# Splitting the group-A softmax handoff and the gate-row scans into finer steps, with new spacing for the B and C side work

A Trainium2 kernel in raw Bass, reviewed for correctness before it was run.

## The reference

~~~python
import math
import jax
import jax.numpy as jnp
from jax import lax
import numpy as np
D_MODEL = 1024
BATCH = 1
SEQ = 256
DEPTH = 2
DEC_BATCH = 1
DEC_SEQ = 512
PAST_LEN = 128
F32 = jnp.float32
NORM_EPS = 1e-6
HEAD_DIM = 64
ROT_DIM = HEAD_DIM // 4
ROPE_THETA = 500000.0
A_PATTERNS = ((128, 1), (512, 4), (2048, 16))
A_GROUPS = len(A_PATTERNS)
A_HEADS = 6
A_WIDTH = A_HEADS * HEAD_DIM
A_QKV = A_GROUPS * A_WIDTH
B_HEADS = 4
B_HEAD_DIM = 128
B_WIDTH = B_HEADS * B_HEAD_DIM
B_CONV = 3
B_CHUNK = 64
C_HEADS = 4
C_QK_DIM = HEAD_DIM
C_V_DIM = 2 * C_QK_DIM
C_QK_WIDTH = C_HEADS * 2 * C_QK_DIM
C_WIDTH = C_HEADS * C_V_DIM
C_QBLK = 128
N_BRANCH = 3
BRANCH_WIDTH = A_WIDTH + B_WIDTH + C_WIDTH
D_FF = -(-8 * D_MODEL // (3 * 256)) * 256
IN_SPLITS = (A_QKV, A_QKV, A_QKV, B_WIDTH, B_WIDTH, B_WIDTH, 4 * B_HEADS,
             C_QK_WIDTH, C_QK_WIDTH, C_WIDTH, N_BRANCH * D_MODEL)
IN_COLS = sum(IN_SPLITS)
IN_OFFSETS = tuple(int(v) for v in np.cumsum(IN_SPLITS)[:-1])
kernel_name = "hybrid_dilated_mlstm_diffattn_encoder"
def rms_norm(x, g):
    xf = x.astype(F32)
    y = xf * lax.rsqrt(jnp.mean(xf * xf, axis=-1, keepdims=True) + NORM_EPS)
    return (y * g.astype(F32)).astype(x.dtype)
def rotary_tables(seq, dtype):
    inv = ROPE_THETA ** (-jnp.arange(0, ROT_DIM, 2, dtype=F32) / ROT_DIM)
    ang = jnp.arange(seq, dtype=F32)[:, None] * inv[None, :]
    return jnp.cos(ang).astype(dtype), jnp.sin(ang).astype(dtype)
def partial_rotary(x, cos, sin):
    extra = x.ndim - 3
    c = cos.reshape(cos.shape[0], *([1] * extra), cos.shape[1])
    s = sin.reshape(sin.shape[0], *([1] * extra), sin.shape[1])
    half = ROT_DIM // 2
    x1, x2, xp = x[..., :half], x[..., half:ROT_DIM], x[..., ROT_DIM:]
    return jnp.concatenate([x1 * c - x2 * s, x2 * c + x1 * s, xp], axis=-1)
def dilated_window_attention(q, k, v, dilation, half):
    Bn, S, H, Dh = q.shape
    L = S // dilation
    nb = -(-L // half)
    Lp = nb * half
    def to_strided(t):
        return t.reshape(Bn, L, dilation, H, Dh).transpose(0, 2, 3, 1, 4)
    qs, ks, vs = to_strided(q), to_strided(k), to_strided(v)
    qb = jnp.pad(qs, ((0, 0), (0, 0), (0, 0), (0, Lp - L), (0, 0))).reshape(Bn, dilation, H, nb, half, Dh)
    pad_kv = ((0, 0), (0, 0), (0, 0), (half, Lp - L + half), (0, 0))
    kp, vp = jnp.pad(ks, pad_kv), jnp.pad(vs, pad_kv)
    def windows(t):
        return jnp.concatenate(
            [t[:, :, :, j * half:j * half + Lp].reshape(Bn, dilation, H, nb, half, Dh) for j in range(3)], axis=4)
    kw, vw = windows(kp), windows(vp)
    s = jnp.einsum('brhnqd,brhnkd->brhnqk', qb, kw).astype(F32) * (1.0 / math.sqrt(Dh))
    qpos = jnp.arange(nb)[:, None, None] * half + jnp.arange(half)[None, :, None]
    kpos = jnp.arange(nb)[:, None, None] * half + jnp.arange(3 * half)[None, None, :] - half
    mask = (kpos >= 0) & (kpos < L) & (jnp.abs(qpos - kpos) <= half)
    s = jnp.where(mask, s, -1e30)
    mx = jnp.max(s, axis=-1, keepdims=True)
    p = jnp.exp(s - mx)
    den = jnp.sum(p, axis=-1, keepdims=True)
    o = jnp.einsum('brhnqk,brhnkd->brhnqd', (p / den).astype(v.dtype), vw)
    lse = (mx + jnp.log(den))[..., 0]
    o = o.reshape(Bn, dilation, H, Lp, Dh)[:, :, :, :L].transpose(0, 3, 1, 2, 4).reshape(Bn, S, H, Dh)
    lse = lse.reshape(Bn, dilation, H, Lp)[:, :, :, :L].transpose(0, 3, 1, 2).reshape(Bn, S, H)
    return o, lse
def mlstm_chunkwise(q, k, v, log_i, log_f):
    Bn, H, S, Dh = q.shape
    L = B_CHUNK
    nc = S // L
    def chunks(t):
        return jnp.moveaxis(t.astype(F32).reshape(Bn, H, nc, L, *t.shape[3:]), 2, 0)
    xs = (chunks(q), chunks(k), chunks(v), chunks(log_i), chunks(log_f))
    tri = jnp.tril(jnp.ones((L, L), dtype=bool))
    def step(carry, inp):
        C, n, m = carry
        qt, kt, vt, li, lf = inp
        b = jnp.cumsum(lf, axis=-1)
        b_last = b[..., -1]
        logD = jnp.where(tri, b[..., :, None] - b[..., None, :] + li[..., None, :], -jnp.inf)
        inter = b + m[..., None]
        m_t = jnp.maximum(inter, jnp.max(logD, axis=-1))
        sc = jnp.einsum('bhtd,bhsd->bhts', qt, kt) * jnp.exp(logD - m_t[..., None])
        w_inter = jnp.exp(inter - m_t)
        num = w_inter[..., None] * jnp.einsum('bhtd,bhde->bhte', qt, C) + jnp.einsum('bhts,bhse->bhte', sc, vt)
        den = w_inter * jnp.einsum('bhtd,bhd->bht', qt, n) + jnp.sum(sc, axis=-1)
        h = num / jnp.maximum(jnp.abs(den), jnp.exp(-m_t))[..., None]
        g = b_last[..., None] - b + li
        m_new = jnp.maximum(b_last + m, jnp.max(g, axis=-1))
        decay = jnp.exp(b_last + m - m_new)
        wk = jnp.exp(g - m_new[..., None])[..., None] * kt
        C_new = decay[..., None, None] * C + jnp.einsum('bhsd,bhse->bhde', wk, vt)
        n_new = decay[..., None] * n + jnp.sum(wk, axis=2)
        return (C_new, n_new, m_new), h
    init = (jnp.zeros((Bn, H, Dh, Dh), F32), jnp.zeros((Bn, H, Dh), F32), jnp.zeros((Bn, H), F32))
    _, hs = lax.scan(step, init, xs)
    return jnp.moveaxis(hs, 0, 2).reshape(Bn, H, S, Dh)
def diff_attention(q, k, v, lam):
    Bn, S, H, _, dk = q.shape
    dv = v.shape[-1]
    nq = S // C_QBLK
    qb = jnp.moveaxis(q.reshape(Bn, nq, C_QBLK, H, 2, dk), 1, 0)
    scale = 1.0 / math.sqrt(dk)
    def block(qblk):
        s = jnp.einsum('bqhmd,bkhmd->bhmqk', qblk, k).astype(F32) * scale
        p = jax.nn.softmax(s, axis=-1)
        a = p[:, :, 0] - lam * p[:, :, 1]
        return jnp.einsum('bhqk,bkhe->bqhe', a.astype(v.dtype), v)
    o = lax.map(block, qb)
    return jnp.moveaxis(o, 0, 1).reshape(Bn, S, H, dv)
def encoder_layer(x, layer_idx, norm1_g, w_in, a_qn_g, a_kn_g, b_conv_w, b_conv_b, b_wq, b_wk, b_gate_bias,
                  b_hn_g, c_qn_g, c_kn_g, c_lambda, c_hn_g, w_branch, w_out, norm2_g, w_ffn_in, w_ffn_out):
    Bn, S, _ = x.shape
    dt = x.dtype
    cos, sin = rotary_tables(S, dt)
    xn = rms_norm(x, norm1_g)
    proj = xn @ w_in
    (a_q, a_k, a_v, b_c, b_v, b_o, b_g, c_q, c_k, c_v, gate_pre) = jnp.split(proj, IN_OFFSETS, axis=-1)
    shp = (Bn, S, A_GROUPS, A_HEADS, HEAD_DIM)
    qa = partial_rotary(rms_norm(a_q.reshape(shp), a_qn_g), cos, sin)
    ka = partial_rotary(rms_norm(a_k.reshape(shp), a_kn_g), cos, sin)
    va = a_v.reshape(shp)
    outs, lses = [], []
    for g, (window, dil) in enumerate(A_PATTERNS):
        o_g, l_g = dilated_window_attention(qa[:, :, g], ka[:, :, g], va[:, :, g], dil, window // (2 * dil))
        outs.append(o_g)
        lses.append(l_g)
    alpha = jax.nn.softmax(jnp.stack(lses, axis=0), axis=0)
    o_a = jnp.sum(alpha[..., None] * jnp.stack(outs, axis=0).astype(F32), axis=0).astype(dt)
    o_a = o_a.reshape(Bn, S, A_WIDTH)
    pad = B_CONV // 2
    cp = jnp.pad(b_c, ((0, 0), (pad, pad), (0, 0)))
    conv = b_conv_b
    for j in range(B_CONV):
        conv = conv + cp[:, j:j + S] * b_conv_w[j]
    u = jax.nn.silu(conv).reshape(Bn, S, B_HEADS, B_HEAD_DIM)
    qb = jnp.einsum('bshd,hde->bhse', u, b_wq)
    kb = jnp.einsum('bshd,hde->bhse', u, b_wk) * (1.0 / math.sqrt(B_HEAD_DIM))
    vb = b_v.reshape(Bn, S, B_HEADS, B_HEAD_DIM).transpose(0, 2, 1, 3)
    gts = (b_g.astype(F32).reshape(Bn, S, 4, B_HEADS) + b_gate_bias.astype(F32)).transpose(2, 0, 3, 1)
    h_fwd = mlstm_chunkwise(qb, kb, vb, gts[0], jax.nn.log_sigmoid(gts[1]))
    flip = lambda t: jnp.flip(t, axis=2)
    h_bwd = flip(mlstm_chunkwise(flip(qb), flip(kb), flip(vb), flip(gts[2]), jax.nn.log_sigmoid(flip(gts[3]))))
    hb = (h_fwd + h_bwd).transpose(0, 2, 1, 3)
    hb = rms_norm(hb, b_hn_g.reshape(B_HEADS, B_HEAD_DIM)).astype(dt)
    o_b = jax.nn.sigmoid(b_o) * hb.reshape(Bn, S, B_WIDTH)
    cshp = (Bn, S, C_HEADS, 2, C_QK_DIM)
    qc = partial_rotary(rms_norm(c_q.reshape(cshp), c_qn_g), cos, sin)
    kc = partial_rotary(rms_norm(c_k.reshape(cshp), c_kn_g), cos, sin)
    vc = c_v.reshape(Bn, S, C_HEADS, C_V_DIM)
    lam_init = 0.8 - 0.6 * math.exp(-0.3 * layer_idx)
    lf = c_lambda.astype(F32)
    lam = jnp.exp(jnp.sum(lf[0] * lf[1])) - jnp.exp(jnp.sum(lf[2] * lf[3])) + lam_init
    o_c = diff_attention(qc, kc, vc, lam)
    o_c = (rms_norm(o_c, c_hn_g) * (1.0 - lam_init)).reshape(Bn, S, C_WIDTH)
    gates = jax.nn.sigmoid(gate_pre).reshape(Bn, S, N_BRANCH, D_MODEL)
    y_a = o_a @ w_branch[:A_WIDTH]
    y_b = o_b @ w_branch[A_WIDTH:A_WIDTH + B_WIDTH]
    y_c = o_c @ w_branch[A_WIDTH + B_WIDTH:]
    mixed = gates[:, :, 0] * y_a + gates[:, :, 1] * y_b + gates[:, :, 2] * y_c
    x = x + mixed @ w_out
    hg, hu = jnp.split(rms_norm(x, norm2_g) @ w_ffn_in, 2, axis=-1)
    return x + (jax.nn.silu(hg) * hu) @ w_ffn_out
def run_trunk(x, weights):
    for layer in range(DEPTH):
        x = encoder_layer(x, layer, *[w[layer] for w in weights])
    return x
def setup_inputs(seed: int = 0) -> dict:
    key = jax.random.key(seed)
    ks = jax.random.split(key, 24)
    def nrm(k, shape, scale):
        return jax.random.normal(k, shape, F32) * scale
    def gain(k, shape):
        return 1.0 + 0.05 * jax.random.normal(k, shape, F32)
    forget_mask = jnp.array([0.0, 1.0, 0.0, 1.0], F32)[None, :, None]
    forget_init = jnp.linspace(3.0, 6.0, B_HEADS, dtype=F32)[None, None, :]
    return {
        "x_prompt": nrm(ks[0], (BATCH, SEQ, D_MODEL), 1.0),
        "x_sample": nrm(ks[1], (DEC_BATCH, DEC_SEQ, D_MODEL), 1.0),
        "norm1_g": gain(ks[2], (DEPTH, D_MODEL)),
        "w_in": nrm(ks[3], (DEPTH, D_MODEL, IN_COLS), D_MODEL ** -0.5),
        "a_qn_g": gain(ks[4], (DEPTH, HEAD_DIM)),
        "a_kn_g": gain(ks[5], (DEPTH, HEAD_DIM)),
        "b_conv_w": nrm(ks[6], (DEPTH, B_CONV, B_WIDTH), B_CONV ** -0.5),
        "b_conv_b": nrm(ks[7], (DEPTH, B_WIDTH), 0.02),
        "b_wq": nrm(ks[8], (DEPTH, B_HEADS, B_HEAD_DIM, B_HEAD_DIM), B_HEAD_DIM ** -0.5),
        "b_wk": nrm(ks[9], (DEPTH, B_HEADS, B_HEAD_DIM, B_HEAD_DIM), B_HEAD_DIM ** -0.5),
        "b_gate_bias": nrm(ks[10], (DEPTH, 4, B_HEADS), 0.1) + forget_mask * forget_init,
        "b_hn_g": gain(ks[11], (DEPTH, B_WIDTH)),
        "c_qn_g": gain(ks[12], (DEPTH, C_QK_DIM)),
        "c_kn_g": gain(ks[13], (DEPTH, C_QK_DIM)),
        "c_lambda": nrm(ks[14], (DEPTH, 4, C_QK_DIM), 0.1),
        "c_hn_g": gain(ks[15], (DEPTH, C_V_DIM)),
        "w_branch": nrm(ks[16], (DEPTH, BRANCH_WIDTH, D_MODEL), B_WIDTH ** -0.5),
        "w_out": nrm(ks[17], (DEPTH, D_MODEL, D_MODEL), D_MODEL ** -0.5),
        "norm2_g": gain(ks[18], (DEPTH, D_MODEL)),
        "w_ffn_in": nrm(ks[19], (DEPTH, D_MODEL, 2 * D_FF), D_MODEL ** -0.5),
        "w_ffn_out": nrm(ks[20], (DEPTH, D_FF, D_MODEL), D_FF ** -0.5),
    }
def reference(x_prompt, x_sample, norm1_g, w_in, a_qn_g, a_kn_g, b_conv_w, b_conv_b, b_wq, b_wk, b_gate_bias,
              b_hn_g, c_qn_g, c_kn_g, c_lambda, c_hn_g, w_branch, w_out, norm2_g, w_ffn_in, w_ffn_out):
    weights = (norm1_g, w_in, a_qn_g, a_kn_g, b_conv_w, b_conv_b, b_wq, b_wk, b_gate_bias, b_hn_g,
               c_qn_g, c_kn_g, c_lambda, c_hn_g, w_branch, w_out, norm2_g, w_ffn_in, w_ffn_out)
    y_prompt = run_trunk(x_prompt, weights)
    y_sample = run_trunk(x_sample, weights)
    return (y_prompt, y_sample)
_drawn_inputs = setup_inputs
def setup_inputs(seed=0):
    import zlib
    import numpy as np
    out = dict(_drawn_inputs(seed))
    spreads = {}
    factors = {'a_qn_g': 8.0, 'a_kn_g': 8.0}
    for name, (base, spread) in spreads.items():
        noise = np.random.default_rng([zlib.crc32(name.encode()), seed]).standard_normal(out[name].shape)
        drawn = base * np.exp(spread * noise) if base else spread * noise
        out[name] = jnp.asarray(drawn.astype(out[name].dtype))
    for name, factor in factors.items():
        out[name] = (out[name] * factor).astype(out[name].dtype)
    return out
~~~

## The kernel before

This version passed the check below.

Parts that the change does not touch are left out, as marked.

~~~python
from contextlib import ExitStack
import concourse.bass as bass
from concourse import mybir
import numpy as np
F32 = mybir.dt.float32
F32R = mybir.dt.float32r
ALU = mybir.AluOpType
ACT = mybir.ActivationFunctionType
AX_X = mybir.AxisListType.X
P = 128
D = 1024
KD = D // P
DEPTH = 2
SEQS = ((0, 2), (2, 4))
NT = 6
TOK = NT * P
HALF_TOK = TOK // 2
EPS = 1e-6
HD = 64
ROT = 8
A_H = 6
A_G = 3
A_W = A_H * HD
A_DIL = (1, 4, 16)
B_H = 4
B_W = B_H * P
C_H = 4
C_W = C_H * P
D_FF = 2816
FF_TILES = D_FF // P
GROUPS = FF_TILES // 2
IN_COLS = 3 * A_G * A_W + 3 * B_W + 16 + 3 * C_W + 3 * D
COL_B = 3 * A_G * A_W
COL_BG = COL_B + 3 * B_W
COL_C = COL_BG + 16
COL_GATE = COL_C + 3 * C_W
MIX_ROWS = ((0, 3), (3, 4), (7, 4))
RAW = 3
SUB = 1024
OUT_PART = A_W + 2 * A_H
def chunk_list():
    chunks = []
    for g in range(A_G):
        for part in range(3):
            col = part * A_G * A_W + g * A_W
            chunks.append(("a", [("in", 2 * j, 2, col, A_W) for j in range(4)]))
    chunks.append(("bc", [("in", 0, 8, COL_B + h * P, P) for h in range(B_H)]))
    chunks.append(("bg", [("in", 0, 8, COL_BG, 16)]))
# ... lines 49 to 60 left out
CHUNKS = chunk_list()
FIRST_SUB = [sum(len(s) for _, s in CHUNKS[:c]) for c in range(len(CHUNKS) + 1)]
C_BC, C_BG, C_BVO, C_C, C_GATE, C_BRANCH, C_OUT = 9, 10, 11, 13, 16, 22, 26
FFN_SUB0 = FIRST_SUB[-1]
WOUT = [(0, 0), (1, 0), (0, 1), (1, 1), (2, 0), (2, 1), (3, 0), (3, 1), (4, 0), (5, 0), (4, 1), (5, 1)]
def chunk_of(s):
    kind = s[0]
    if kind == "piece":
        return s[1], None
    if kind == "bc":
        return C_BC, s[1]
    if kind == "bg":
        return C_BG, 0
    if kind == "gate":
        return C_GATE + (8 * s[1] + s[2]) // 4, s[2] % 4
    if kind == "branch":
        b, j = s[1], s[2] // 2
        return (C_BRANCH + j // 2, j % 2) if b == 0 else (C_BRANCH + 1 + b, j)
    if kind == "wout":
        return C_OUT + s[2], None
    return None, None
GAP_A, GAP_B, GAP_C, ROUND = (1, 2, 4, 2.5), (4, 6, 4), (3, 6), 0.5
def prep_list():
    order, preps, units = [], [], []
    for g in range(A_G):
        for s, (t0, n) in enumerate(SEQS):
            base = len(preps)
            for t in range(n + (g == 0)):
                preps.append((g, s, t if t < n else None, t))
                u = t - 1 if g == 0 else t
                if u >= 0:
                    units.append((g, s, u, [base + u, base + u + 1] if g == 0 else [base + u]))
    loaded = folded = 0
    for u in range(len(units) + 1):
        while loaded < len(preps) and (loaded < 3 or 1 + max(
                i for i, x in enumerate(units) if loaded - 3 in x[3]) <= u):
            order.append((("a_load", loaded), 0))
            loaded += 1
        if u == len(units):
            break
        while folded <= units[u][3][-1]:
            order.append((("a_fold", folded), GAP_A[0]))
            folded += 1
        order += [(("a_score", u), GAP_A[1]), (("a_turn", u), GAP_A[2]), (("a_out", u), GAP_A[3])]
    return preps, units, order
PREPS, UNITS, A_ORDER = prep_list()
LAST_USE = [1 + max(u for u, x in enumerate(UNITS) if p in x[3]) for p in range(len(PREPS))]
# ... lines 108 to 122 left out
def tables():
    inv = (np.float32(500000.0) ** (-np.arange(0, 16, 2, dtype=np.float32) / np.float32(16))).astype(np.float32)
    pos = (P * np.arange(4)[None, :] + np.arange(P)[:, None]).astype(np.float32)
    ang = (pos[:, :, None] * inv[None, None, :]).astype(np.float32)
    rope = np.concatenate([np.cos(ang), np.sin(ang)], axis=2).astype(np.float32)
    r, c = np.arange(P)[:, None], np.arange(P)[None, :]
    up, low = c >= r, c <= r
    keep = [up & (c >= 64), up, low, low & (c < 64), abs(r - c) <= 64, r // 64 == c // 64,
            r // 32 == c // 32, r // 16 == c // 16]
    masks = np.stack([np.where(k, 0.0, -1e30) for k in keep], axis=1).astype(np.float32)
    lam = np.array([[0.8 - 0.6 * np.exp(-0.3 * i), 0.2 + 0.6 * np.exp(-0.3 * i)] for i in range(DEPTH)], np.float32)
    return {"t_rope": rope, "t_masks": masks, "t_ident": np.eye(P, dtype=np.float32),
            "t_lam": np.repeat(lam[:, None, :], P, axis=1).copy()}
def mask_of(g, s, t):
    if g == 0:
        return slice(0, 3, 2) if t == 0 else slice(1, 4, 2) if t == SEQS[s][1] - 1 else slice(1, 3)
    m = {(1, 1): 4, (1, 0): 5, (2, 1): 6, (2, 0): 7}[g, s]
    return slice(m, m + 1)
B_UNITS = [(s, h) for s in range(2) for h in range(B_H)]
def b_order():
    order = [(("b_gates",), 1), (("b_columns",), 22), (("b_conv", 0), 2)]
    for u in range(len(B_UNITS)):
        order += [(("b_qk", u), GAP_B[0]), (("b_decay", u), 0)]
        if u + 1 < len(B_UNITS):
            order.append((("b_conv", u + 1), 0))
        order += [(("b_score", u), GAP_B[1]), (("b_out", u), GAP_B[2])]
    return order
C_UNITS = [(s, t, h) for s, (t0, n) in enumerate(SEQS) for t in range(n) for h in range(C_H)]
def c_order():
    order, u0, p0 = [(("c_lambda",), 0)], 0, 0
    for s, (t0, n) in enumerate(SEQS):
        for t in range(n):
            order += [(("c_fold", p0 + t), GAP_C[0])]
        m = n * C_H
        for i in range(m + 2):
            if i < m:
                order.append((("c_score", u0 + i), GAP_C[1]))
            if 1 <= i <= m:
                order.append((("c_turn", u0 + i - 1), 0 if i < m else 5))
            if i >= 2:
                order.append((("c_out", u0 + i - 2), 0 if i < m else 3))
                if (i - 2) % C_H == C_H - 1:
                    order.append((("c_norm", p0 + (i - 2) // C_H), 0))
        u0 += m
        p0 += n
    return order
C_PREPS = [(s, t) for s, (t0, n) in enumerate(SEQS) for t in range(n)]
def side_order():
    order = list(A_ORDER) + [(("a_merge", 0), 5)]
    for t in range(NT):
        order += [(("a_merge", t + 1), 0)] if t + 1 < NT else []
        order.append((("turn", 0, t), 6))
    order += b_order() + [(("turn_load", 1, 0), 0), (("turn_load", 1, 1), 0)] + c_order()
    turns = [("turn", b, t) for b in (1, 2) for t in range(NT)]
    for i, turn in enumerate(turns):
        order.append((turn, 2))
        if i + 2 < len(turns):
            order.append((("turn_load",) + turns[i + 2][1:], 0))
    return order
def dense_cost(s):
    if s[0] == "piece":
        return 3.9 if s[1] < 9 else 5.2
    if s[0] == "branch":
        return 0.97 * MIX_ROWS[s[1]][1]
    return 7.7
def side_needs(s):
    kind = s[0]
    if kind == "a_load":
        return ("piece", 3 * PREPS[s[1]][0] + 3, 1) if PREPS[s[1]][0] < 2 else ("bc", 1)
    if kind == "b_gates":
        return ("piece", C_C, 0)
    if kind == "c_lambda":
        return ("gate", 0, 0)
    if kind == "turn" and s[1] > 0:
        return ("gate", 2, KD - 1) if s[1] == 1 else ("branch", 0, KD - 1)
    return None
def schedule():
    steps = [("rms", 0), ("first", 0), ("first", 1), ("rms", 1), ("first", 2), ("first", 3), ("norm", 0), ("rms", 2),
             ("first", 4), ("first", 5), ("norm", 1), ("rms", 3), ("first", 6), ("first", 7)]
    for t in range(4):
        steps += [("piece", 0, t), ("norm", t + 2)] + ([("rms", t + 4)] if t < 2 else []) + [("piece", 1, t)]
    steps += [("piece", 0, 4), ("piece", 0, 5), ("piece", 1, 4), ("piece", 1, 5)]
    dense = [("piece", 2, t) for t in range(NT)] + [("piece", c, t) for c in range(3, 9) for t in range(NT)]
    dense += [("bc", h) for h in range(B_H)] + [("bg",)]
    dense += [("piece", c, t) for c in range(C_BVO, C_GATE) for t in range(NT)]
# ... lines 208 to 210 left out
    while dense or side:
        ready = bool(side) and (side_needs(side[0][0]) is None or side_needs(side[0][0]) in gone)
        d = dense[0] if dense else None
        blocked = d is None or (d[0] == "branch" and ("turn", d[1], NT - 1) not in gone)
        if ready and (blocked or since + ROUND * dense_cost(d) * (side[0][1] > 0) >= side[0][1]):
            step, gap = side.pop(0)
            if gap:
# ... lines 218 to 236 left out
STEPS = schedule()
DENSE = [s for s in STEPS if s[0] in ("piece", "bc", "bg", "gate", "branch", "turn", "wout")]
INDEX = {s: n for n, s in enumerate(DENSE)}
DONE_AT = [1 + max(n for s, n in INDEX.items() if chunk_of(s)[0] == c) for c in range(len(CHUNKS))]
STAGED = [s for s in DENSE if s[0] in ("piece", "bc", "bg", "gate", "branch")]
STAGE = {s: m for m, s in enumerate(STAGED)}
STORES = len(STAGED) - KD
HEADS = {s: i for i, s in enumerate([s for s in STAGED if s[0] == "piece" and (
    s[1] % 3 < 2 if s[1] < 9 else s[1] in (C_C, C_C + 1))])}
PLAIN = {s: i for i, s in enumerate([s for s in STAGED if s not in HEADS and s[0] != "branch"])}
# ... lines 247 to 255 left out
SPLITS = split_plan()
class Tally:
    def __init__(self, eng, sem):
        self.eng, self.sem, self.n, self.base = eng, sem, 0, 0
    def __call__(self, ins):
        ins.then_inc(self.sem, 1)
        self.n += 1
    def wait(self):
        self.eng.wait_ge(self.sem, self.base + self.n)
    def link(self, ins):
        self(ins)
        self.wait()
def build(nc, io):
    ctx = ExitStack()
    with ctx:
        def sb(name, shape, dt=F32):
            return ctx.enter_context(nc.sbuf_tensor(name, shape, dt))
        def sem(name):
            s = ctx.enter_context(nc.semaphore(name))
# ... lines 275 to 277 left out
        def dram(name, shape):
            return nc.dram_tensor(name, shape, F32, kind="Internal").ap()
# ... lines 280 to 313 left out
        ps = ctx.enter_context(nc.psum_tensor("ps", [P, 8, 512], F32))
# ... lines 315 to 423 left out
        FREED = []
# ... lines 425 to 450 left out
        start = ctx.enter_context(nc.semaphore("start"))
# ... lines 452 to 465 left out
        with nc.Fori(0, DEPTH) as layer:
            with nc.Block() as block:
# ... lines 468 to 543 left out
                def _(pool):
# ... lines 545 to 607 left out
                    def load_prep(p):
# ... lines 609 to 623 left out
                        if g == 0:
                            if tq is not None:
                                p0, m, row, step = token_rows(g, s, tq, False)[0]
                                pool.dma_start(a_in[:, r, 0, :], qkv_a[row:row + m, 0, 0, :]
                                               ).then_inc(a_loaded[r], 16)
                                loads[r] += 1
                            p0, m, row, step = kv[0]
                            pool.dma_start(a_in[p0:p0 + m, r, 1:3, :], qkv_a[row:row + m, 1:3, 0, :]
                                           ).then_inc(a_loaded[r], 16)
                            loads[r] += 1
                        else:
                            for p0, m, row, step in kv:
                                pool.dma_start(a_in[p0:p0 + m, r, :, :],
                                               qkv_a[row:row + step * (m - 1) + 1:step, :, g, :]
                                               ).then_inc(a_loaded[r], 16)
                                loads[r] += 1
                    def store_unit(u):
                        g, s, t, _ = UNITS[u]
                        pool.wait_ge(a_ov, u + 1)
                        for p0, m, row, step in token_rows(g, s, t, False):
                            pool.dma_start(parts_a[row:row + step * (m - 1) + 1:step, g, :], a_o[p0:p0 + m, u % 2, :]
                                           ).then_inc(a_stored[u % 2], 16)
                    def load_merge(t):
# ... lines 647 to 653 left out
                    def load_conv(u):
                        s, h = B_UNITS[u]
                        t0, n = SEQS[s]
                        if u:
                            pool.wait_ge(b_conv, u)
                        pool.dma_start(b_c[:, 1:1 + n * P], conv_in[h * P:(h + 1) * P, t0 * P:(t0 + n) * P]
                                       ).then_inc(b_cin, 16)
# ... lines 661 to 668 left out
                    def load_c(p):
# ... lines 670 to 672 left out
                        if p == 0:
                            pool.wait_ge(b_store, 16 * len(B_UNITS))
                            pool.dma_start(c_e[:, 0, 0:4 * HD], io["c_lambda"][layer].rearrange("a b -> (a b)")
                                           .partition_broadcast(P)).then_inc(c_lamin, 16)
                        else:
# ... lines 678 to 691 left out
                        src = o_tok[b - 1, t * P:(t + 1) * P, :]
                        pool.dma_start(turn_in[:, t % 2, :], src).then_inc(t_in[t % 2], 16)
                    for step in STEPS:
                        kind = step[0]
                        if step in STAGE:
                            store_staged(step)
                        if kind == "a_load":
                            load_prep(step[1])
                        elif kind == "a_out":
                            store_unit(step[1])
                        elif kind == "a_merge":
                            if step[1] == 0:
                                load_merge(0)
                            if step[1] + 1 < NT:
                                load_merge(step[1] + 1)
                        elif kind == "b_gates":
                            pool.wait_ge(d_done, INDEX["turn", 0, NT - 1] + 1)
                            wait_stage(STAGE["bg",])
                            for d in range(2):
                                pool.dma_start(g_li[0:4, d, :], gates_b[8 * d:8 * d + 4, :]).then_inc(bg_in, 16)
                                pool.dma_start(g_lf[0:4, d, :], gates_b[8 * d + 4:8 * d + 8, :]).then_inc(bg_in, 16)
                        elif kind == "b_columns":
                            pool.wait_ge(bg_cols, 2)
                            pool.dma_start(b_w[:, 0, :, :], io["b_wq"][layer].rearrange("h d e -> d h e")
                                           ).then_inc(b_win, 16)
                            pool.dma_start(b_w[:, 1, :, :], io["b_wk"][layer].rearrange("h d e -> d h e")
                                           ).then_inc(b_win, 16)
                            pool.dma_start(b_hg, io["b_hn_g"][layer].partition_broadcast(P)).then_inc(b_win, 16)
                            wait_stage(STAGE["piece", C_C - 1, NT - 1])
                            load_conv(0)
                            load_vo(0)
                        elif kind == "b_conv" and step[1] + 1 < len(B_UNITS):
                            load_conv(step[1] + 1)
                        elif kind == "b_out":
# ... lines 726 to 733 left out
                        elif kind == "c_lambda":
                            wait_stage(STAGE["piece", C_GATE - 1, NT - 1])
                            load_c(0)
                        elif kind == "c_fold":
                            p = step[1]
                            if p + 1 < NT and C_PREPS[p + 1][0] == C_PREPS[p][0]:
# ... lines 740 to 763 left out
                def _(act):
# ... lines 765 to 800 left out
                    def dense(step):
                        n = INDEX[step]
                        kind = step[0]
                        if step in HEADS:
                            w, i = (A_W if step[1] < 9 else 512), HEADS[step]
                            act.wait_ge(d_done, n + 1)
                            act.activation(ps_pair(n)[:, 1, 0:w], ps_pair(n)[:, 0, 0:w], ACT.Square).then_inc(h_sq, 1)
                            act.wait_ge(h_ss, i + 1)
                            rstd(head_s[:, 1, 0:w // HD], head_s[:, 0, 0:w // HD], HD).then_inc(h_rstd, 1)
                        elif kind == "piece":
                            w = A_W if step[1] < 9 else 512
                            dst = stage_slot(step)[:, 0:w]
                            act.wait_ge(d_done, n + 1)
# ... lines 814 to 835 left out
                                           ps_pair(n)[:, 0, 0:k * P].rearrange("p (k n) -> p k n", k=k),
                                           ACT.Copy).then_inc(t_hi, 1)
                    def side_step(step):
                        kind = step[0]
                        if kind == "a_fold":
                            p = step[1]
                            r = p % 3
                            act.wait_ge(a_tr, p + 1)
                            if p >= 3:
                                act.wait_ge(a_pv, LAST_USE[p - 3])
                            act.activation(a_qk[:, r, :, :].rearrange("p i n -> p (i n)"), side[:, 0:2 * A_W],
                                           ACT.Copy).then_inc(a_qkt, 1)
                        elif kind == "a_score":
                            u = step[1]
                            nk = len(UNITS[u][3])
                            act.wait_ge(a_mx, u + 1)
                            for h in range(A_H):
                                pr = a_p[:, h * nk * P:(h + 1) * nk * P]
                                ins = act.activation(pr, pr, ACT.Exp, bias=unit_s[:, h:h + 1], scale=HD ** -0.5,
                                                     accum_out=a_o[:, u % 2, A_W + A_H + h:A_W + A_H + h + 1])
                            ins.then_inc(a_pr, 1)
                        elif kind == "a_turn":
                            u = step[1]
                            nk = len(UNITS[u][3])
                            act.wait_ge(a_ptr, u + 1)
                            act.activation(a_pt[:, 0:512 * nk], side[:, 0:512 * nk], ACT.Copy).then_inc(a_pta, 1)
                        elif kind == "a_merge":
                            t = step[1]
                            act.wait_ge(m_dif, t + 1)
                            act.activation(m_w[:, 0:18], m_w[:, 0:18], ACT.Exp, scale=HD ** -0.5).then_inc(m_exp, 1)
                        elif kind == "b_gates":
                            act.wait_ge(bg_abs, 1)
                            chain.link(act.activation(g_f[0:4, :, :], g_f[0:4, :, :], ACT.Exp, scale=-1.0))
                            act.activation(g_f[0:4, :, :], g_f[0:4, :, :], ACT.Ln, bias=1.0).then_inc(bg_ln, 1)
                        elif kind == "b_columns":
                            act.wait_ge(bg_col, 1)
                            act.activation(b_g.rearrange("p d t h -> p (d t h)"), side[:, 0:48], ACT.Copy
                                           ).then_inc(bg_cols, 1)
                            act.activation(b_fl.rearrange("p d t h -> p (d t h)"), side[:, 48:96], ACT.Exp,
                                           scale=-1.0).then_inc(bg_cols, 1)
                        elif kind == "b_conv":
                            u = step[1]
                            n = SEQS[B_UNITS[u][0]][1]
                            act.wait_ge(b_conv, u + 1)
                            sigmoid(b_t[:, 0:n * P], b_u[:, 0:n * P]).then_inc(b_exp, 1)
                        elif kind == "b_score":
# ... lines 882 to 908 left out
                        elif kind == "b_out":
# ... lines 910 to 914 left out
                            act.wait_ge(b_ssq, u + 1)
                            rstd(unit_s[:, 20:20 + n], unit_s[:, 16:16 + n], P).then_inc(b_rs, 1)
                        elif kind == "c_lambda":
                            act.wait_ge(c_lam, 1)
                            act.activation(lam[:, 2:4], lam[:, 0:2], ACT.Exp).then_inc(c_lam, 1)
                        elif kind == "c_fold":
                            p = step[1]
                            s, t = C_PREPS[p]
# ... lines 923 to 927 left out
                        elif kind == "c_score":
# ... lines 929 to 933 left out
                            for m in range(2):
                                act.activation(c_e[:, m, 0:n * P], side[:, 512 * m:512 * m + n * P], ACT.Exp,
                                               bias=unit_s[:, 34 + m:35 + m], scale=HD ** -0.5,
                                               accum_out=unit_s[:, 36 + m:37 + m]).then_inc(c_ex, 1)
                        elif kind == "c_turn":
                            u = step[1]
# ... lines 940 to 944 left out
                        elif kind == "c_norm":
# ... lines 946 to 948 left out
                            act.wait_ge(co_ss, p + 1)
                            rstd(unit_s[:, 52:56], unit_s[:, 48:52], P).then_inc(co_rs, 1)
                        elif kind == "ffn_split":
                            act.wait_ge(d_done, INDEX["wout", NT - 1, 0] + 1)
# ... lines 953 to 998 left out
                def _(dve):
# ... lines 1000 to 1022 left out
                    def normed_heads(step, pair):
                        _, c, t = step
                        i, m = HEADS[step], STAGE[step]
                        w, gain, q_k = (A_W, a_gain, c % 3) if c < 9 else (C_W, c_gain, c - C_C)
                        n = w // HD
                        heads = lambda ap: ap.rearrange("p (h c) -> p h c", c=HD)
                        dst, tab = heads(stage[:, m % 2, 0:w]), rope[:, t if t < SEQS[1][0] else t - SEQS[1][0], :]
                        dve.wait_ge(h_sq, i + 1)
# ... lines 1031 to 1036 left out
                        dve.tensor_tensor(dst, heads(pair[:, 0, 0:w]), head_s[:, 1, 0:n].unsqueeze(2).to_broadcast(
                            [P, n, HD]), ALU.mult).then_inc(h_scaled, 1)
                        dve.wait_ge(h_scaled, i + 1)
                        chain.link(dve.tensor_tensor(dst, dst, gain[:, q_k, :].unsqueeze(1).to_broadcast([P, n, HD]),
                                                     ALU.mult))
                        x12 = dst[:, :, 0:2 * ROT].rearrange("p h (i c) -> p h i c", i=2)
                        for k in range(2):
                            chain(dve.tensor_tensor(rot[:, k, 0:n], x12, tab[:, k * ROT:(k + 1) * ROT].unsqueeze(1).unsqueeze(
                                1).to_broadcast([P, n, 2, ROT]), ALU.mult))
                        chain.wait()
                        chain(dve.tensor_tensor(dst[:, :, 0:ROT], rot[:, 0, 0:n, 0, :], rot[:, 1, 0:n, 1, :],
                                                ALU.subtract))
# ... lines 1049 to 1095 left out
                            xx = x[:, t, h * 512:(h + 1) * 512]
                            dve.tensor_tensor(xx, ps_pair(n)[:, 0, :], xx, ALU.add).then_inc(x_new, 1)
                    def side_step(step):
                        kind = step[0]
                        if kind == "a_score":
                            u = step[1]
                            g, s, t, pr = UNITS[u]
                            nk = len(pr)
                            dve.wait_ge(a_sc, u + 1)
                            if u >= 1:
                                dve.wait_ge(a_ptr, u)
                            if u >= 2:
                                dve.wait_ge(a_stored[u % 2], 16 * A_STORES[u - 2][u % 2])
                            mk = masks[:, mask_of(g, s, t), :]
                            for h in range(A_H):
                                sl = slice(h * nk * P, (h + 1) * nk * P)
                                chain(dve.tensor_tensor_reduce(
                                    a_p[:, sl].rearrange("p (k n) -> p k n", k=nk),
                                    score_bank(nk, h).rearrange("p (k n) -> p k n", k=nk), mk, 1.0, -3e38, ALU.add, ALU.max,
                                    a_o[:, u % 2, A_W + h:A_W + h + 1]))
                            chain.wait()
                            dve.tensor_scalar(unit_s[:, 0:A_H], a_o[:, u % 2, A_W:A_W + A_H], -HD ** -0.5, None,
                                              ALU.mult).then_inc(a_mx, 1)
                        elif kind == "a_turn":
                            u = step[1]
                            nk = len(UNITS[u][3])
                            dve.wait_ge(a_ptr, u + 1)
                            dve.tensor_copy(a_pt[:, 512 * nk:768 * nk], side[:, 512 * nk:768 * nk]).then_inc(a_ptd, 1)
                        elif kind == "a_out":
                            u = step[1]
                            dve.wait_ge(a_pv, u + 1)
                            dve.tensor_copy(a_o[:, u % 2, 0:A_W], side[:, 1536:1536 + A_W]).then_inc(a_ov, 1)
                        elif kind == "a_merge":
                            t = step[1]
                            dve.wait_ge(m_loaded[t % 2], 16 * (t // 2 + 1))
                            mi = m_in[:, t % 2, :, :]
                            if t >= 2:
                                dve.wait_ge(d_done, INDEX["turn", 0, t - 2] + 1)
                            mxs, den = mi[:, :, A_W:A_W + A_H], mi[:, :, A_W + A_H:]
                            w = m_w[:, 0:18].rearrange("p (g h) -> p g h", g=A_G)
                            top, wd, tot = m_w[:, 18:24], m_w[:, 24:42].rearrange("p (g h) -> p g h", g=A_G), m_w[:, 42:48]
                            chain.link(dve.tensor_tensor(top, mxs[:, 0, :], mxs[:, 1, :], ALU.max))
                            chain.link(dve.tensor_tensor(top, top, mxs[:, 2, :], ALU.max))
                            dve.tensor_tensor(w, mxs, top.unsqueeze(1).to_broadcast([P, A_G, A_H]), ALU.subtract
                                              ).then_inc(m_dif, 1)
                            dve.wait_ge(m_exp, t + 1)
# ... lines 1142 to 1144 left out
                            chain.link(dve.reciprocal(tot, tot))
                            chain.link(dve.tensor_tensor(wd, w, tot.unsqueeze(1).to_broadcast([P, A_G, A_H]), ALU.mult))
                            for g in range(A_G):
                                chain(dve.tensor_tensor(
                                    m_sc[:, g], mi[:, g, 0:A_W].rearrange("p (h c) -> p h c", h=A_H),
                                    wd[:, g, :].unsqueeze(2).to_broadcast([P, A_H, HD]), ALU.mult))
                            chain.wait()
                            chain.link(dve.tensor_tensor(m_sc[:, 0], m_sc[:, 0], m_sc[:, 1], ALU.add))
                            dve.tensor_tensor(m_o[:, t % 2, :].rearrange("p (h c) -> p h c", h=A_H), m_sc[:, 0],
                                              m_sc[:, 2], ALU.add).then_inc(m_out, 1)
                        elif kind == "b_gates":
                            dve.wait_ge(d_done, INDEX["turn", 0, NT - 1] + 1)
                            chain(dve.memset(g_zero, 0.0))
                            dve.wait_ge(bg_in, 64)
                            for d in range(2):
                                for k, v in enumerate((g_li, g_lf)):
                                    chain(dve.tensor_scalar(v[0:4, d, :], v[0:4, d, :], gate_bias[0:4, 2 * d + k:2 * d + k + 1],
                                                            None, ALU.add))
                            chain.wait()
                            dve.scalar_tensor_tensor(g_f[0:4, :, :], g_lf[0:4, :, :], -1.0, g_lf[0:4, :, :], ALU.mult,
                                                     ALU.max).then_inc(bg_abs, 1)
                            chain.link(dve.tensor_scalar(g_lf[0:4, :, :], g_lf[0:4, :, :], 0.0, None, ALU.min))
                            dve.wait_ge(bg_ln, 1)
                            chain.link(dve.tensor_tensor(g_lf[0:4, :, :], g_lf[0:4, :, :], g_f[0:4, :, :],
                                                         ALU.subtract))
                            for d in range(2):
                                for t0, n in SEQS:
                                    sl = slice(t0 * P, (t0 + n) * P)
                                    def rv(ap):
                                        v = ap[0:4, d, sl]
                                        return v if d == 0 else v[:, ::-1]
                                    li, lf, ff, mx = rv(g_li), rv(g_lf), rv(g_f), rv(nmx)
                                    chain.link(dve.tensor_tensor_scan(ff, g_zero[0:4, 0:n * P], lf, 0.0, ALU.add, ALU.add))
                                    chain.link(dve.tensor_tensor(li, li, ff, ALU.subtract))
                                    chain.link(dve.tensor_tensor_scan(mx, li, li, 0.0, ALU.max, ALU.max))
                                    chain.link(dve.tensor_tensor(ff, ff, mx, ALU.add))
                                    dve.tensor_scalar(mx, mx, -1.0, None, ALU.mult).then_inc(bg_scan, 1)
                        elif kind == "b_conv":
                            u = step[1]
                            s, h = B_UNITS[u]
                            n = SEQS[s][1]
                            S = n * P
# ... lines 1187 to 1190 left out
                            chain(dve.memset(b_c[:, S + 1:S + 2], 0.0))
                            chain.wait()
                            dve.wait_ge(b_cin, 16 * (u + 1))
                            uu = b_u[:, 0:S]
# ... lines 1195 to 1200 left out
                            dve.scalar_tensor_tensor(uu, b_c[:, 2:S + 2], conv_w[:, 2, h:h + 1], uu, ALU.mult,
                                                     ALU.add).then_inc(b_conv, 1)
                            dve.wait_ge(b_exp, u + 1)
                            dve.tensor_tensor(uu, uu, b_t[:, 0:S], ALU.mult).then_inc(b_u_s, 1)
# ... lines 1205 to 1226 left out
                        elif kind == "b_out":
# ... lines 1228 to 1230 left out
                            S = n * P
                            dve.wait_ge(b_nd, u + 1)
                            nd = side[:, 0:512 * n].rearrange("p (t d n) -> p t d n", t=n, d=2)
                            r = unit_s[:, 0:2 * n].rearrange("p (t d) -> p t d", t=n)
                            hb = [b_d[:, i, 0:S].rearrange("p (t e) -> p t e", t=n) for i in range(2)]
                            if u:
# ... lines 1237 to 1242 left out
                            for i in range(2):
                                chain(dve.tensor_tensor(hb[i], nd[:, :, i, 0:P], r[:, :, i:i + 1].to_broadcast(
                                    [P, n, P]), ALU.mult))
                            chain.wait()
                            o = b_o[:, 0:n, :]
                            dve.tensor_tensor(o, hb[0], hb[1], ALU.add).then_inc(b_h, 1)
                            dve.wait_ge(b_sq, u + 1)
                            dve.tensor_reduce(unit_s[:, 16:16 + n], b_t[:, 0:S].rearrange("p (t e) -> p t e", t=n),
                                              AX_X, ALU.add).then_inc(b_ssq, 1)
                            dve.wait_ge(b_rs, u + 1)
                            chain.link(dve.tensor_tensor(o, o, unit_s[:, 20:20 + n].unsqueeze(2).to_broadcast([P, n, P]),
                                                         ALU.mult))
                            chain.link(dve.tensor_tensor(o, o, b_hg[:, h * P:(h + 1) * P].unsqueeze(1).to_broadcast(
# ... lines 1256 to 1258 left out
                        elif kind == "c_lambda":
                            dve.wait_ge(c_lamin, 16)
                            cl = c_e[:, 0, 0:256].rearrange("p (i c) -> p i c", i=4)
                            for i in range(2):
                                chain(dve.tensor_tensor_reduce(
                                    c_at[:, i * HD:(i + 1) * HD], cl[:, 2 * i, :], cl[:, 2 * i + 1, :], 1.0, 0.0,
                                    ALU.mult, ALU.add, unit_s[:, 60 + i:61 + i]))
                            chain.wait()
                            dve.tensor_copy(lam[:, 0:2], unit_s[:, 60:62]).then_inc(c_lam, 1)
                            dve.wait_ge(c_lam, 2)
                            chain.link(dve.tensor_tensor(lam[:, 0:1], lam[:, 2:3], lam[:, 3:4], ALU.subtract))
# ... lines 1270 to 1640 left out
_INS = ["x_prompt", "x_sample", "norm1_g", "w_in", "a_qn_g", "a_kn_g", "b_conv_w", "b_conv_b", "b_wq", "b_wk",
        "b_gate_bias", "b_hn_g", "c_qn_g", "c_kn_g", "c_lambda", "c_hn_g", "w_branch", "w_out", "norm2_g", "w_ffn_in",
        "w_ffn_out"]
_OUTS = [("y_prompt", (1, 256, D)), ("y_sample", (1, 512, D))]
def kernel(**inputs):
# ... lines 1646 to 1653 left out
    for name, a in given.items():
        arrays[f"in_{name}"] = a
        io[name] = nc.dram_tensor(f"in_{name}", a.shape, _mybir.dt.from_np(a.dtype), kind="ExternalInput").ap()
    for name, shape in _OUTS:
        io[name] = nc.dram_tensor(f"out_{name}", shape, F32, kind="ExternalOutput").ap()
# ... lines 1659 to 1662 left out
~~~

## The change

The change makes the side work finer grained so that it hides better behind the dense matmuls. VectorE now hands group-A row maxima to ScalarE in two halves of three heads, so the exponentials of the first half overlap the masked max of the second. The gate rows are loaded in their own early step (`b_rows`), and the two scan directions become separate steps (`b_scan`), so VectorE can serve dense evacuations between them. The gaps before `b_gates`, `b_columns`, `b_conv` and every `c_fold` are retuned to match.

~~~diff
--- before.py
+++ after.py
@@ -78,9 +78,9 @@
         return (C_BRANCH + j // 2, j % 2) if b == 0 else (C_BRANCH + 1 + b, j)
     if kind == "wout":
         return C_OUT + s[2], None
     return None, None
-GAP_A, GAP_B, GAP_C, ROUND = (1, 2, 4, 2.5), (4, 6, 4), (3, 6), 0.5
+GAP_A, GAP_B, GAP_C, ROUND = (1, 2, 4, 2.5), (4, 6, 4), (4, 6), 0.5
 def prep_list():
     order, preps, units = [], [], []
     for g in range(A_G):
         for s, (t0, n) in enumerate(SEQS):
@@ -139,9 +139,10 @@
     m = {(1, 1): 4, (1, 0): 5, (2, 1): 6, (2, 0): 7}[g, s]
     return slice(m, m + 1)
 B_UNITS = [(s, h) for s in range(2) for h in range(B_H)]
 def b_order():
-    order = [(("b_gates",), 1), (("b_columns",), 22), (("b_conv", 0), 2)]
+    order = [(("b_rows",), 0), (("b_gates",), 4), (("b_scan", 0), 6), (("b_scan", 1), 5), (("b_columns",), 6),
+             (("b_conv", 0), 0)]
     for u in range(len(B_UNITS)):
         order += [(("b_qk", u), GAP_B[0]), (("b_decay", u), 0)]
         if u + 1 < len(B_UNITS):
             order.append((("b_conv", u + 1), 0))
@@ -151,9 +152,9 @@
 def c_order():
     order, u0, p0 = [(("c_lambda",), 0)], 0, 0
     for s, (t0, n) in enumerate(SEQS):
         for t in range(n):
-            order += [(("c_fold", p0 + t), GAP_C[0])]
+            order += [(("c_fold", p0 + t), GAP_C[0] if t else 14 - 5 * s)]
         m = n * C_H
         for i in range(m + 2):
             if i < m:
                 order.append((("c_score", u0 + i), GAP_C[1]))
@@ -188,9 +189,9 @@
 def side_needs(s):
     kind = s[0]
     if kind == "a_load":
         return ("piece", 3 * PREPS[s[1]][0] + 3, 1) if PREPS[s[1]][0] < 2 else ("bc", 1)
-    if kind == "b_gates":
+    if kind == "b_rows":
         return ("piece", C_C, 0)
     if kind == "c_lambda":
         return ("gate", 0, 0)
     if kind == "turn" and s[1] > 0:
@@ -703,9 +704,9 @@
                             if step[1] == 0:
                                 load_merge(0)
                             if step[1] + 1 < NT:
                                 load_merge(step[1] + 1)
-                        elif kind == "b_gates":
+                        elif kind == "b_rows":
                             pool.wait_ge(d_done, INDEX["turn", 0, NT - 1] + 1)
                             wait_stage(STAGE["bg",])
                             for d in range(2):
                                 pool.dma_start(g_li[0:4, d, :], gates_b[8 * d:8 * d + 4, :]).then_inc(bg_in, 16)
@@ -847,10 +848,11 @@
                                            ACT.Copy).then_inc(a_qkt, 1)
                         elif kind == "a_score":
                             u = step[1]
                             nk = len(UNITS[u][3])
-                            act.wait_ge(a_mx, u + 1)
                             for h in range(A_H):
+                                if h % (A_H // 2) == 0:
+                                    act.wait_ge(a_mx, 2 * u + 1 + h // (A_H // 2))
                                 pr = a_p[:, h * nk * P:(h + 1) * nk * P]
                                 ins = act.activation(pr, pr, ACT.Exp, bias=unit_s[:, h:h + 1], scale=HD ** -0.5,
                                                      accum_out=a_o[:, u % 2, A_W + A_H + h:A_W + A_H + h + 1])
                             ins.then_inc(a_pr, 1)
@@ -1107,16 +1109,20 @@
                             if u >= 2:
                                 dve.wait_ge(a_stored[u % 2], 16 * A_STORES[u - 2][u % 2])
                             mk = masks[:, mask_of(g, s, t), :]
                             for h in range(A_H):
+                                if h == A_H // 2:
+                                    chain.wait()
+                                    dve.tensor_scalar(unit_s[:, 0:h], a_o[:, u % 2, A_W:A_W + h], -HD ** -0.5, None,
+                                                      ALU.mult).then_inc(a_mx, 1)
                                 sl = slice(h * nk * P, (h + 1) * nk * P)
                                 chain(dve.tensor_tensor_reduce(
                                     a_p[:, sl].rearrange("p (k n) -> p k n", k=nk),
                                     score_bank(nk, h).rearrange("p (k n) -> p k n", k=nk), mk, 1.0, -3e38, ALU.add, ALU.max,
                                     a_o[:, u % 2, A_W + h:A_W + h + 1]))
                             chain.wait()
-                            dve.tensor_scalar(unit_s[:, 0:A_H], a_o[:, u % 2, A_W:A_W + A_H], -HD ** -0.5, None,
-                                              ALU.mult).then_inc(a_mx, 1)
+                            dve.tensor_scalar(unit_s[:, A_H // 2:A_H], a_o[:, u % 2, A_W + A_H // 2:A_W + A_H],
+                                              -HD ** -0.5, None, ALU.mult).then_inc(a_mx, 1)
                         elif kind == "a_turn":
                             u = step[1]
                             nk = len(UNITS[u][3])
                             dve.wait_ge(a_ptr, u + 1)
@@ -1166,9 +1172,10 @@
                             chain.link(dve.tensor_scalar(g_lf[0:4, :, :], g_lf[0:4, :, :], 0.0, None, ALU.min))
                             dve.wait_ge(bg_ln, 1)
                             chain.link(dve.tensor_tensor(g_lf[0:4, :, :], g_lf[0:4, :, :], g_f[0:4, :, :],
                                                          ALU.subtract))
-                            for d in range(2):
+                        elif kind == "b_scan":
+                            for d in (step[1],):
                                 for t0, n in SEQS:
                                     sl = slice(t0 * P, (t0 + n) * P)
                                     def rv(ap):
                                         v = ap[0:4, d, sl]
~~~

## The check

The check is the build for the chip, then a run in the instruction-level simulator with its race detector on. The run must end, and the outputs must be finite and agree with the reference within bounds. The ways it can end:

A. it passes
B. a data race: two accesses to the same memory (SBUF, PSUM or DRAM) that nothing orders, a PSUM bank conflict among them
C. a semaphore race: a wait that different increments can meet, or an increment or clear that is not ordered with a wait and can change what the wait sees
D. deadlock or hang: instructions wait on each other for ever, whether the build finds the cycle, the simulator stops, or the run times out
E. NaN or inf turns up in an output or on the way
F. wrong values: finite, but they differ from the reference by more than the check allows
G. a read of memory that was never written or still holds another tile's data, or an access out of bounds
H. the build refuses the kernel: no space, an operand or instruction that the hardware rules do not allow, or a check of the builder such as low-precision accumulation
I. the chip stops the program with an error

## The review, before the run

**a_mx counts.** VectorE now increments `a_mx` twice per unit, at `h == A_H // 2` and after the loop. ScalarE waits for `2 * u + 1 + h // (A_H // 2)`, which is 2u+1 before head 0 and 2u+2 before head 3. Over 18 units the semaphore runs 1 to 36 with one producer in order, so each wait has a single meeting point. Any other engine waiting on `a_mx` at the old scale would wake too early. PE needs no such wait: its transposes over the score banks need `a_pr`, which ScalarE raises only after passing 2u+2.

**First half handed over early.** `chain.wait()` precedes the first `tensor_scalar`, so the three reduces have landed in `a_p` and in the max columns of `a_o`. The increment sits on the `tensor_scalar`, so `unit_s[:, 0:3]` is written before ScalarE reads it.

**New overlap between ScalarE and VectorE.** While VectorE works on heads 3 to 5, ScalarE touches these places:
- `a_p` of heads 0 to 2, a disjoint slice.
- Bias columns `unit_s[:, 0:3]`, against VectorE's 3:6.
- `a_o` sum columns from `A_W + 6`, against max columns `A_W + 3` to `A_W + 5`.

All are disjoint bytes. This exponential reads and writes `a_p`, which PE later transposes and so lies in SBUF. It therefore adds no ScalarE access to the score banks that VectorE is reading.

**Reuse across units.** `dve.wait_ge(a_ptr, u)` comes before any write of unit u. It implies the previous unit's exponentials and PE reads are over, covering both `a_p` and `unit_s`. The `a_stored` wait still precedes the first `a_o` write, and ScalarE's sums inherit it through 2u+1.

**Gate rows.** Pool's loads move to `b_rows` with the same waits (`d_done` for the last `turn 0`, then the `bg` store). There are four DMAs, and `bg_in` still reaches 64. VectorE's `b_gates` still waits for 64, then exchanges `bg_abs` and `bg_ln` once with ScalarE.

**Scans.** The loop body is unchanged under `for d in (step[1],)`, and both directions are scheduled. `bg_scan` still totals 4. The last `b_gates` operation is `chain.link`ed, so `g_lf` is complete; the `g_zero` memset was waited for too. `g_zero` must now survive dense steps between scans. Dense VectorE work visibly uses `stage`, `rot`, `head_s` and PSUM. The memset's `d_done` wait on the last `turn 0` suggests any storage sharing is with finished group-A work. `g_f` and `g_li` look like sources for the column transposes, so they already had to survive dense work until `b_columns`.

**Order and deadlock.** Pool, ScalarE, VectorE and PE walk one `STEPS` list, and `b_rows`, `b_gates`, `b_scan 0`, `b_scan 1`, `b_columns` keep producers before consumers. `side_needs` moves to `b_rows`, the first of these. An engine with no branch for the new kinds falls through its if chain. The PE transposes should sit in `b_columns`, matching the old 22-unit gap and ScalarE's wait for `bg_col`. The C gaps only shift steps; a blocked `branch` still lets side work drain.

**Least trust.** `("b_conv", 0)` now follows `b_columns` with gap 0. VectorE's edge memsets of `b_c` run before the `b_cin` wait. If `b_c` shares storage with the gate rows, they need their own order against PE's reads; the waits just above them are not visible. The old gap of 2 gave little protection: half of a 5.2 piece already satisfies it when the counter restarts at zero. The convolution proper is ordered through `bg_cols`, Pool's load and `b_cin`.

**Numerics.** The operations and operands are the same, only regrouped, so values do not change.

Chances: A 84%, B 6%, C 1%, D 4%, E 1%, F 2%, G 1%, H 1%, I 0%.

Forecast: A

## The result

The version passed the check.

## Which parts matter

Each of these was run through the same check:

- the change without its part at lines 707 to 853 (from `elif kind == "b_gates":`) of the kernel before: failed with a data race ("RaceCondition: Single-core race (core 0) / READ(arena) without proper synchronization with prior op WRITE(arena) which is DVE instruction #144, but this READ is only synchronized with DVE instructions through #143. / Prior Instruction I-3858 : DVE TENSOR_TENSOR_REDUCE_ADD_MAX out=[dt.float32@arena_set+6528:[[10400, 128], [1, 256]], dt.float32@arena_set+9219:[[10400, 128], [1, 1]]] in=[dt.float32@ps_set+3328:[[4096, 128], [1, 256]], dt.float32@masks_set:[[1024, 128], [256, 2], [1, 128]], -300000000000000000000000000000000000000, 1] isa_opcode=175 verify=T")
- the change without its part at lines 1111 to 1111 (from `sl = slice(h * nk * P, (h + 1) * nk * P)`) of the kernel before: read memory that it had not written, or went out of bounds ("RuntimeError: Attempt to read data for sbuf tensor unit_s (id: 30) accessed memory that's uninitialized")
- the change without its part at lines 1117 to 1170 (from `dve.tensor_scalar(unit_s[:, 0:A_H], a_o[:, u % 2, A_W:A_W + A_H], -HD `) of the kernel before: failed with a data race ("RaceCondition: Single-core race (core 0) / WRITE(unit_s) without proper synchronization with prior op READ(unit_s) which is Activation instruction #96, but this WRITE is only synchronized with Activation instructions through #95. / Prior Instruction I-1898 : ACT Activation wait:S[a_mx]>=1 out=[dt.float32@arena_set+5760:[[10400, 128], [1, 256]], dt.float32@arena_set+9222:[[10400, 128], [1, 1]]] in=[dt.float32@arena_set+5760:[[10400, 128], [1, 256]], dt.float32@unit_s_set:[[64, 128], [1, 1]], 0.125, 0] func=ActivationFunctionType.Exp ")

## Why

The riskiest place is the new half-and-half handoff in `a_score`. It has three pieces: VectorE's early increment, VectorE's narrowed last write, and ScalarE's rescaled wait. Each of the three runs with a part left out breaks a different one.

**Wait scale.** VectorE raises `a_mx` twice per unit. ScalarE waits with `act.wait_ge(a_mx, 2 * u + 1 + h // (A_H // 2))`, so unit 0 asks for 1 before head 0 and 2 before head 3. With the part at lines 707 to 853 left out, the old `act.wait_ge(a_mx, u + 1)` asks only for 1 before all six heads.

The detector then names a read of the arena against a `TENSOR_TENSOR_REDUCE` writing 256 arena columns from 6528, with its maximum in column 9219. The third run's message shows head 0 of the same slot at 5760, its sum in 9222 and its bias in column 0 of `unit_s`. So the maximum of head 0 is in 9216, and 5760 + 3·256 = 6528 with 9216 + 3 = 9219 is head 3. The read is synchronized through VectorE instruction #143 and the unsafe write is #144. That fits unit 0, where the first `tensor_scalar` directly precedes head 3's reduce. The message does not name the reading engine; ScalarE's exponential of head 3 is the reader that fits.

**First write.** `dve.tensor_scalar(unit_s[:, 0:h], ...)` with h = 3 now supplies the biases of heads 0 to 2. Without the part at line 1111 the one remaining increment follows a write of columns 3 to 5 only. ScalarE passes its wait for 1 and reads bias columns that were never written, which is the uninitialized read reported on `unit_s`. After that, the wait for 2 would have had no second increment in unit 0; that stage was not reached.

**Second write.** `dve.tensor_scalar(unit_s[:, A_H // 2:A_H], ...)` leaves columns 0 to 2 alone while ScalarE may be reading them. With the old full-width write the detector reports a write of `unit_s` against ScalarE instruction #96, whose printed wait is `S[a_mx]>=1` and whose bias starts at column 0: head 0 of unit 0. The values rewritten would be the same; the missing order is the fault.

**The rest of the overlap.** The messages place `a_p` and the `a_o` columns in the arena and the scores in `ps`, so ScalarE's early exponentials stay off the score banks. Heads, maximum columns and sum columns are disjoint. `dve.wait_ge(a_ptr, u)` still guards reuse in the next unit.

**Gate rows and scans.** Pool's four loads in `b_rows` still bring `bg_in` to 64, and `b_gates` still waits for 64 before using the rows. `b_gates` ends in a `chain.link`, so `g_lf` is complete before `b_scan`. Each scan runs one direction, so `bg_scan` still reaches 4. Any clobbering of `g_zero`, `g_li` or `g_f` by VectorE steps between the scans would follow program order and might be no race, but it would most likely change values, and the outputs agreed with the reference within the check's bounds.

**What is not settled.** The left-out parts were grouped. Lines 707 to 853 hold both the `b_rows` move and the ScalarE wait, and lines 1117 to 1170 hold both the second write and the scan split. The failures shown belong to the `a_mx` handoff alone. The gate split and the new gaps were not run on their own; that they are safe rests on the full pass and on the waits quoted. The storage of `b_c` and of the gate rows is in lines left out.

## On a chip

The pass says nothing of whether the finer steps save time, which is measured nowhere here. On a chip ScalarE and VectorE may not touch one PSUM bank and quadrant at once (the Trainium skill, PSUM page), but by the code and the tool messages the new overlap in `a_score` keeps ScalarE's reads and writes in SBUF. No chip run is shown.

## The review in hindsight

The review was right, and the steps that decided it are its first three: two increments against waits of 2u+1 and 2u+2, the first `tensor_scalar` placed after `chain.wait()`, and the list of disjoint columns, "Bias columns `unit_s[:, 0:3]`, against VectorE's 3:6". The three left-out runs break the scale of the wait, the presence of the first write (its place after `chain.wait()` is tested by no run), and the split of the columns. Its inference that `a_p` lies in SBUF is borne out by the tool messages, which place it in the arena, a tensor apart from `ps`, whose eight banks of 512 fp32 columns are all of PSUM.

It named `("b_conv", 0)` with gap 0 as the place deserving the least trust. No run isolates that place; the full version passed with it. The gate rows and scans were argued from order and counts, and the pass agrees, but no run separates them either.

## What to carry to other kernels

When one handoff is split into two on the same semaphore, check at least these together: the number of increments, the scale of every wait on that semaphore, the range that each half writes, and that the early write follows a wait or an explicit drain for the instructions of its own engine whose results it reads. Leaving behind the wait's scale, the early write with its increment, or the narrowed range broke this kernel in a different way each: a wait that passed too early, a read of columns never written, or a rewrite of columns already being read. A late write must stay off what the consumer may be reading, or be ordered after that read, even where it would store the same values, because the race detector goes by order and not by value.
